# A change to a kernel

A Trainium2 kernel in raw Bass. Each change is traced through the code before it is run; then its result is given, and at the end why.

## The inputs

From the reference program:

~~~python
D_MODEL = 1024
BATCH = 1
SEQ = 256
DEPTH = 2
HEAD_DIM = 64
N_FOX = 6
N_DSA = 5
N_SB = 5
N_IDX_HEADS = 8
IDX_DIM = 64
TOPK_MAX = 256
N_MEM = 256
N_CA_HEADS = 4
CA_HEAD_DIM = 128
D_FF = 2816
ROPE_THETA = 10000.0
Q_BLOCK = 128
NORM_EPS = 1e-6
N_BRANCH = 3
HALF_STEP = 0.5
FGATE_BIAS_OFFSET = 3.0
FOX_W = N_FOX * HEAD_DIM
DSA_W = N_DSA * HEAD_DIM
SB_W = N_SB * HEAD_DIM
CA_W = N_CA_HEADS * CA_HEAD_DIM
IN_SPLITS = (3 * FOX_W, N_FOX, 3 * DSA_W, N_IDX_HEADS * IDX_DIM, IDX_DIM, N_IDX_HEADS, 3 * SB_W, N_BRANCH * D_MODEL)
D_IN = 3 * FOX_W + N_FOX + 3 * DSA_W + N_IDX_HEADS * IDX_DIM + IDX_DIM + N_IDX_HEADS + 3 * SB_W + N_BRANCH * D_MODEL
MIX_WIDTH = D_MODEL
SSD_HEADS = 8
SSD_HEAD_DIM = 64
SSD_INNER = SSD_HEADS * SSD_HEAD_DIM
SSD_GROUPS = 2
SSD_STATE = 128
SSD_CONV = 4
SSD_CHUNK = 256
SSD_XBC = SSD_INNER + 2 * SSD_GROUPS * SSD_STATE
SC_HEADS = 4
SC_HEAD_DIM = 64
SC_WIDTH = SC_HEADS * SC_HEAD_DIM
SC_CONV = 3
NSA_HEADS = 4
NSA_HEAD_DIM = 64
def setup_inputs(seed=0):
    out = dict(first_inputs(seed))
    for name, value in second_inputs(seed + 1).items():
        if name != "x":
            out[name + "_2"] = value
    return out
def setup_inputs(seed=0):
    import zlib
    import numpy as np
    out = dict(_drawn_inputs(seed))
    spreads = {}
    factors = {'ca_norm': 6.855,
     'mem_norm': 6.093,
     'ssd_d_2': 5.052,
     'ssd_norm_w_2': 3.205,
     'cmp_k_pos_2': 64.0,
     'cmp_v_pos_2': 28.475,
     'ffn_norm_w_2': 3.147,
     'ffn_conv_b_2': 3.199,
     'final_norm_w_2': 8.691,
     'ffn2_norm': 3.374}
    for name, (base, spread) in spreads.items():
        noise = np.random.default_rng([zlib.crc32(name.encode()), seed]).standard_normal(out[name].shape)
        drawn = base * np.exp(spread * noise) if base else spread * noise
        out[name] = jnp.asarray(drawn.astype(out[name].dtype))
    for name, factor in factors.items():
        out[name] = (out[name] * factor).astype(out[name].dtype)
    return out
~~~

## The kernel

This version passes the check below. Parts that the changes do not touch are left out, as marked.

~~~python
import numpy as np
import concourse.bass as bass
from concourse import mybir
import itertools
from contextlib import ExitStack
F32 = mybir.dt.float32
I32 = mybir.dt.int32
ALU = mybir.AluOpType
ACT = mybir.ActivationFunctionType
AX = mybir.AxisListType
P = 128
D = 1024
S = 256
T = S // P
C = D // P
# ... lines 16 to 19 left out
CA_H, CA_W = 4, 512
# ... lines 21 to 95 left out
    def value(self, name):
        return self.n.get(name, 0)
class Banks:
# ... lines 99 to 112 left out
        b, _ = self.queue.pop(0)
# ... lines 114 to 126 left out
    def set_free(self, queue):
        self.count(len(self.queue))
        self.queue = queue
# ... lines 130 to 132 left out
    def released(self, name="dve_released"):
        return self.n.value(name) + sum(r == name for _, r in self.queue)
def build(nc, io, out, plan, found):
    const_at, _ = constants()
    n_const = sum(w for _, w in const_at.values())
    ctx = ExitStack()
    with ctx:
        ctx.enter_context(nc.allow_non_contiguous_dma(reason="a few broadcast vectors"))
        def sb(name, shape, dt=F32):
            return ctx.enter_context(nc.sbuf_tensor(name, shape, dt))
# ... lines 143 to 145 left out
        hT = sb("hT", [P, C, S])
# ... lines 147 to 151 left out
        work = sb("work", [P, 7680])
# ... lines 153 to 165 left out
        dmask = sb("dmask", [P, T, S])
        bank = [ctx.enter_context(nc.psum_tensor(f"bank{i}", [P, 512], F32)) for i in range(8)]
# ... lines 168 to 173 left out
        class Carve:
            def __init__(self, t, at=0):
                self.t, self.at = t, at
            def __call__(self, *dims):
                w = int(np.prod(dims))
                v = self.t[:, self.at:self.at + w]
                self.at += w
                assert self.at <= self.t.shape[1]
                if len(dims) == 2:
                    return v.rearrange("p (a b) -> p a b", b=dims[1])
                if len(dims) == 3:
                    return v.rearrange("p (a b c) -> p a b c", b=dims[1], c=dims[2])
                return v
        cw = Carve(work)
        guT = cw(22, S)
        cw = Carve(work)
# ... lines 190 to 192 left out
        cw = Carve(work)
        zS, lS, lbS, LS = (cw(N_SB, TRI) for _ in range(4))
        cw = Carve(work)
        csc, cpT = cw(T, CA_H, S), cw(CA_H, T * S)
        cw = Carve(work)
        hsT = cw(C, S)
        memG = ixs
        cw = Carve(work)
# ... lines 201 to 209 left out
        cw = Carve(work)
        mixer_sums = [cw(4, 512) for _ in range(2)] + [oT.rearrange("p (a b) s -> p a (b s)", b=2)]
        ca = Carve(arena)
        cqT, ckT, cv, coT = ca(CA_H, S), ca(CA_H, S), ca(T, CA_W), ca(CA_H, S)
# ... lines 214 to 222 left out
        g3 = gates[:, :, :].rearrange("p a b -> p (a b)")
        cg = Carve(g3)
        mT, cbT, xdt, zE = cg(SSD_H, TRI), cg(2, TRI), cg(T, SSD_W), cg(4, S)
        cg = Carve(g3)
# ... lines 227 to 232 left out
        ca = Carve(arena, 3 * 4 * 512)
        mem_rows, mem_sq = ca(T, D), ca(T, D)
        ang = mem_sq.rearrange("p t (f s) -> p t f s", s=S)[:, :, 0:2, :]
# ... lines 236 to 241 stand in the diff
        ms, rstd, nhalf = cs_(2), cs_(2), cs_(2)
        ms2, rstd2, gg = cs_(2), cs_(2), cs_(C)
# ... lines 244 to 254 left out
        sem = {name: ctx.enter_context(nc.semaphore(name)) for name in (
            [f"weights_in{r}" for r in range(RING)]
            + ["ident_in", "x_in0", "x_in1", "consts_in",
# ... lines 258 to 279 left out
               "sums_made", "pair_read", "pair_staged", "product_done", "snapped", "t_ready", "tg_ready", "turn_done", "turn_kept",
               "halves_turned", "turned_used", "keys_turned", "keys_doubled",
               "rstd2_done", "up_moved",
# ... lines 283 to 289 stand in the diff
               "operand_ready",
               "pool_ready",
               "sin_in", "sin_out",
# ... lines 293 to 295 left out
        def seen(engine, kind):
            i = seen_at.get((engine, kind), 0)
            seen_at[engine, kind] = i + 1
            return bank[where[kind][i]]
        def whole(name, o, count):
            return [(name, i, [(o + P * i, P)]) for i in range(count)]
        FQ, FK, IQ = whole("fq", O_FQ, 3), whole("fk", O_FK, 3), whole("iq", O_IQ, 4)
        DQ, DK, SQ, SK = (whole(name, o, 2) for name, o in (("dq", O_DQ), ("dk", O_DK), ("sq", O_SQ), ("sk", O_SK)))
        DSQ = ("dsq", 2, [(O_DQ + 2 * P, HD), (O_SQ + 2 * P, HD)])
        DSK = ("dsk", 2, [(O_DK + 2 * P, HD), (O_SK + 2 * P, HD)])
        FIRST1 = FQ + FK[0:1]
        GATES = whole("gate", O_G, 24)
        IK = ("ik", 0, [(O_IK, HD), (O_IK, HD)])
        PAIRS1 = (list(zip(IQ, FK[1:3] + SQ)) + list(zip(DQ, SK)) + [tuple(DK), (DSQ, DSK), (IK, GATES[0])]
# ... lines 310 to 327 left out
        TOK2 = [(Z_DT, 8, 0), (Z_VS, HD, 8), (Z_VW, HD, 8 + HD), (Z_NG, 12, 8 + 2 * HD)]
        EARLY = 4
        EARLY_S = 2
# ... lines 331 to 336 stand in the diff
        ORDER2 = (0, 1, 21) + tuple(range(2, 21))
        EARLY2 = 3
        LOADS2 = (0, 1, 3, 2) + tuple(range(4, 22))
# ... lines 340 to 361 left out
        def blocks_up(r):
            w = ring[r][:, :].rearrange("p (c n) -> p c n", n=S)
            return w[:, 0:4, 0:P], w[:, 4:8, 0:P], w[:, 0:4, P:S], w[:, 4:8, P:S]
# ... lines 365 to 367 left out
        def sums_of(i, n_, js, place=sums):
            return [place[i % 3][:, k, 0:js * n_].rearrange("p (j n) -> p j n", n=n_) for k in range(4)]
        def staged(q, j):
            return b4[:, 2 * j + q % 2, :]
        sum_slots = []
# ... lines 373 to 375 left out
        class Loader:
# ... lines 377 to 385 left out
            def cols(self, w, l, parts, used_by):
                r = self.slot(used_by)
                v = ring[r][:, :].rearrange("p (c n) -> p c n", n=S)
                for a, o, width in parts:
                    self.sp.dma_start(v[:, :, a:a + width], w[l, :, o:o + width].rearrange("(c p) n -> p c n", p=P))\
                        .then_inc(sem[f"weights_in{r}"], 16)
            def down(self, w, l, rows, order=None):
                slots = -(-rows // (2 * P))
# ... lines 394 to 449 left out
        def _(sp):
            n = Counts()
            ld = Loader(sp, n)
# ... lines 453 to 463 left out
            for l in range(DEPTH):
# ... lines 465 to 477 left out
                for m in range(0, C, 2):
                    r = ld.slot(("proj_done", 6))
                    v = ring[r][:, :].rearrange("p (m k n) -> p m k n", m=2, k=C)
                    for j in range(2):
                        cols_ = slice((m + j) * P, (m + j + 1) * P)
                        for k0, w, k_n in ((0, "w_fox_out", 3), (3, "w_dsa_out", 2), (5, "w_sb_out", 2)):
                            sp.dma_start(v[:, j, k0:k0 + k_n, :],
                                         io[w][l, 0:k_n * P, cols_].rearrange("(k p) n -> p k n", p=P))\
                              .then_inc(sem[f"weights_in{r}"], 16)
                        for p0, w in ((0, "w_dsa_out"), (HD, "w_sb_out")):
                            sp.dma_start(v[p0:p0 + HD, j, 7, :], io[w][l, 2 * P:2 * P + HD, cols_])\
# ... lines 489 to 498 stand in the diff
                ld.ffn_s(io["ffn2_w_gu"], io["ffn2_w_down"], l)
            for l in range(DEPTH):
                for tiles in SLOTS2A:
                    ld.cols(io["w_in_2"], l, tile_parts(tiles), ("proj_done", len(tiles)))
                ld.cols(io["w_in_2"], l, tok_parts(TOK2), ("proj_done", T))
# ... lines 504 to 527 left out
        class Slots:
            def __init__(self, n):
                self.n, self.g = n, 0
            def next(self, loads):
                r = self.g % RING
                self.g += 1
                name = f"weights_in{r}"
                self.r, self.loaded = r, (name, self.n(name, 16 * loads))
                return ring[r][:, :], (sem[name], self.loaded[1])
# ... lines 537 to 541 left out
        def _(pe):
            n = Counts()
            banks = Banks(n, where)
            slots = Slots(n)
            def free(kind, releaser="dve_released"):
                last = banks.oldest()
                if last:
                    pe.wait_ge(sem[last[0]], last[1])
                return bank[banks.take(kind, releaser)]
            def acc(m):
                return bank[4 + m // 2][:, (m % 2) * S:(m % 2 + 1) * S]
            def up(b, view, a, width, src, first=False, tile=None):
                for k in range(C):
                    if tile is not None and k == C // 2:
                        norm_step(tile - 0.5)
                    if first and k % 2 == 0:
                        pe.wait_ge(sem["xg_ready"], n("xg_ready"))
                    c = chunk_order[0][k] if first else k
                    mm = pe.matmul(b[0:width, 0:S], view[:, c, a:a + width], src[:, c, :],
                                   start=(k == 0), stop=(k == C - 1))
                return mm
# ... lines 563 to 568 left out
            def norm_step(tile):
                two = two_norms[0]
                sums_at, factors_at = (0.5 if late[0] else 0), (1.5 if two else 1)
                if x_turned[0]:
                    sums_at, factors_at = 1, 1.5
                if tile == sums_at:
                    if x_turned[0]:
                        pe.wait_ge(sem["x_kept"], 4)
                    pe.wait_ge(sem["sums_ready"], n("sums_ready"))
                    for src, a in ((hT, 0), (a4, T)) if two else ((hT, 0),):
                        for t in range(T):
                            mm = pe.matmul(bank[4][:, a + t:a + t + 1], src[:, 0, t * P:(t + 1) * P], ones[:, 0:1],
                                           start=True, stop=True)
                    if x_turned[0]:
                        pe.wait_ge(sem["rows1_in"], 16 * 6)
                        mm = pe.transpose(bank[4][:, S:S + P], rows1[:, :], ident)
                    mm.then_inc(sem["mean_summed"], 1)
                elif tile == factors_at:
                    if two:
                        n("rstd_done", 2)
                        pe.wait_ge(sem["rstd2_done"], n("rstd2_done"))
                    else:
                        pe.wait_ge(sem["rstd_done"], n("rstd_done"))
                    for src, a in ((rstd, 0), (rstd2, S)) if two else ((rstd, 0),):
                        for t in range(T):
                            mm = pe.matmul(bank[5][:, a + t * P:a + (t + 1) * P], src[:, t:t + 1].to_broadcast([P, P]),
                                           ident, start=True, stop=True)
                    mm.then_inc(sem["rstd_spread"], 1)
                    two_norms[0] = late[0] = x_turned[0] = False
# ... lines 598 to 600 left out
            def h_known():
                pe.wait_ge(sem["h_ready"], n("h_ready", 2))
            class Down:
# ... lines 604 to 613 left out
                def load(self, s):
                    view, loaded = slots.next(2 if self.rows(2 * s + 1) < P else 1)
# ... lines 616 to 653 left out
                        up(b, view, j * P, P, xg, first=(k == 0), tile=k).then_inc(sem["proj_done"], 1)
                        norm_step(k)
                pe.wait_ge(sem["t_ready"], n("t_ready"))
# ... lines 657 to 665 left out
                    pe.wait_ge(sem["sums_made"], i + 1)
                    if q == 1:
                        pe.wait_ge(sem["dve_released"], first_read)
                    if q >= 2:
                        pe.wait_ge(sem["pair_read"], pairs_read + q - 1)
# ... lines 671 to 718 left out
                        pe.wait_ge(sem["mem_scaled"], n("mem_scaled"))
# ... lines 720 to 769 left out
                pe.wait_ge(sem["t_ready"], n("t_ready"))
# ... lines 771 to 773 left out
                        pe.wait_ge(sem["dve_released"], tiles_read - 2 * EARLY_S + (1 if i == 1 else 2))
# ... lines 775 to 782 left out
                    pe.wait_ge(sem["sums_made"], i + 1)
# ... lines 784 to 798 left out
            def products(seven, snap0, bank_read=None):
                for i, (a, b_, out_, snap, start) in enumerate(seven):
                    if bank_read:
                        bank_read(i)
                    if snap:
                        pe.wait_ge(sem["snapped"], snap0 + snap)
                    for c in range(4):
                        mm = pe.matmul(out_, a[:, c, :], b_[:, c, :], start=(start and c == 0), stop=(c == 3),
                                       skip_group_check=True)
                    mm.then_inc(sem["product_done"], 1)
# ... lines 809 to 821 left out
                pe.wait_ge(sem["t_ready"], n("t_ready"))
# ... lines 823 to 833 left out
                    pe.wait_ge(sem["sums_made"], i + 1)
                    if q == 1:
                        pe.wait_ge(sem["dve_released"], banks.released())
                    if q >= 2:
                        pe.wait_ge(sem["gate_ready"], gate0 + EARLY2 + q - 1)
                        pe.wait_ge(sem["snapped"], snap0 + 5 * (q - 1))
# ... lines 840 to 846 left out
                    pe.wait_ge(sem["snapped"], snap0 + 5 * (last_ - tiles))
# ... lines 848 to 866 left out
                        pe.wait_ge(sem["sums_made"], i + 1)
# ... lines 868 to 944 left out
            def attention1():
                pe.wait_ge(sem["dve_released"], banks.released() - T)
# ... lines 947 to 1014 left out
                for m in range(C):
                    if m == C - 2:
                        wide = banks.narrow()
                    if m % 2 == 0:
                        view, loaded = slots.next(10)
                        view = view.rearrange("p (m k n) -> p m k n", m=2, k=C)
                        pe.wait_ge(*loaded)
# ... lines 1022 to 1025 left out
                    mm.then_inc(sem["proj_done"], 1)
                    if m == 0:
                        pe.wait_ge(sem["dve_released"], outputs_kept)
# ... lines 1029 to 1034 left out
                          .then_inc(sem["proj_done"], 1)
                merged = n.value("operand_ready")
                b11, b12, b21, b22 = hsT[:, 0:4, 0:P], hsT[:, 0:4, P:S], hsT[:, 4:8, 0:P], hsT[:, 4:8, P:S]
                t1, t2, t3, t4 = merged_t
                all_merged, pairs_read = n("t_ready", 2), n.value("pair_read")
                for last_ in wide:
                    pe.wait_ge(sem[last_[0]], last_[1])
                for q in range(4):
                    slots.next(1)
                    a11, a12, a21, a22 = blocks_up(slots.r)
                    i = len(sum_slots)
                    s1, s2, s3, s4 = sums_of(i, P, 4)
                    ra, rb, rc = (bank[k][:, 0:P] for k in SETS[1 - q % 2])
                    pe.wait_ge(sem["sums_made"], i + 1)
                    if q == 0:
                        pe.wait_ge(sem["operand_ready"], merged + 7)
                    if q >= 2:
                        pe.wait_ge(sem["pair_read"], pairs_read + q - 1)
                    snap0 = n.value("snapped")
                    for a, b_, out_, snap, steps, ends in (
# ... lines 1055 to 1058 left out
                        if q == 0 and snap in (1, 3):
                            pe.wait_ge(sem["t_ready"], all_merged - 1 if snap == 1 else all_merged)
                        if snap:
                            pe.wait_ge(sem["snapped"], snap0 + snap)
# ... lines 1063 to 1066 left out
                            mm.then_inc(sem["product_done"], 1)
                    n("snapped", 4)
                    sum_slots.append((slots.loaded, ("product_done", n("product_done", 7)), (slots.r, None, sums)))
                all_read = n("pair_read", 4)
                banks.set_free([(0, None), (1, None), (2, ("pair_read", all_read)), (3, ("pair_read", all_read))])
                chunk_order[0] = tuple(range(C))
# ... lines 1073 to 1098 stand in the diff
                            h = 2 * i + j
                            mm = pe.matmul(b[:, j * S:(j + 1) * S], cqT[:, h, t * P:(t + 1) * P], ckT[:, h, :],
                                           start=True, stop=True)
                        mm.then_inc(sem["attn_done"], 1)
                for j in range(2):
                    tokens(1, 2 * P, memG, "gate_done", "act_released")
# ... lines 1105 to 1120 left out
                weighed = banks.released() - CA_H
                down(coT, CA_H, lambda k: (sem["dve_released"], weighed + k + 1))
            def mixer2():
                def tiles_of(slots_, kind="proj_done", releaser="dve_released", between=None):
                    for tiles in slots_:
                        view, loaded = slots.next(len(tile_parts(tiles)))
                        view = view.rearrange("p (c n) -> p c n", n=S)
                        pe.wait_ge(*loaded)
# ... lines 1129 to 1160 left out
                pe.wait_ge(sem["dve_released"], banks.released() - 2)
# ... lines 1162 to 1171 left out
                for half in range(2):
                    view, loaded = slots.next(2)
                    view = view.rearrange("p (j n) -> p j n", n=P)
                    pe.wait_ge(*loaded)
# ... lines 1176 to 1201 left out
                pe.wait_ge(sem["dve_released"], banks.released() - 2)
# ... lines 1203 to 1338 left out
        def _(act):
# ... lines 1340 to 1357 left out
                        act.wait_ge(sem["product_done"], p0 + product)
                        act.activation(snaps[q % 2][:, k, :], src_, ACT.Copy).then_inc(sem["snapped"], 1)
# ... lines 1360 to 1388 left out
                        act.wait_ge(sem["proj_done"], done)
# ... lines 1390 to 1416 left out
                        act.wait_ge(sem["product_done"], p0 + product)
                        act.activation(snaps[q % 2][:, k, :], src_, ACT.Copy, scale=SCALE1.get(names[j], 1.0))\
                           .then_inc(sem["snapped"], 1)
# ... lines 1420 to 1425 left out
            def not_read(tiles):
                n("proj_done", tiles)
                for _ in range(tiles):
                    seen("act", "proj_done")
# ... lines 1430 to 1464 left out
                        act.wait_ge(sem["product_done"], p0 + product)
                        act.activation(keep[:, k, :], src, ACT.Copy).then_inc(sem["snapped"], 1)
# ... lines 1467 to 1470 left out
            def ffn2_s(l):
# ... lines 1472 to 1502 left out
                for p in range(EARLY2, len(ORDER2) + 1):
                    q = p - EARLY2
                    ra, _, rc = (bank[k][:, 0:P] for k in SETS[1 - q % 2])
                    keep = snaps[p % 2]
# ... lines 1507 to 1509 left out
                            act.wait_ge(sem["product_done"], p0 + product)
                            act.activation(keep[:, k, :], src, ACT.Copy).then_inc(sem["snapped"], 1)
# ... lines 1512 to 1525 left out
                    if p < len(ORDER2):
                        act.wait_ge(sem["product_done"], p0 + 7)
                        act.activation(b4[:, p % 4, 0:P], ra, ACT.Copy).then_inc(sem["snapped"], 1)
                        act.drain()
                        n("product_done", 7)
            def mem_squares(f):
                if f in (5, 6):
                    t = f - 5
                    act.wait_ge(sem["mem_in"], 16)
                    act.activation(mem_sq[:, t, :], mem_rows[:, t, :], ACT.Square, accum_out=mem_ss[:, t:t + 1])\
                       .then_inc(sem["mem_squared"], 1)
# ... lines 1537 to 1576 left out
            for k in range(4):
                act.wait_ge(sem["x_ready"], n("x_ready"))
                b = bank[4 + k][:, :].rearrange("p (c s) -> p c s", s=S)
                act.activation(hT[:, 2 * k:2 * k + 2, :], b, ACT.Square).then_inc(sem["sq_done"], 1)
                act.activation(xT[:, 2 * k:2 * k + 2, :], b, ACT.Copy).then_inc(sem["x_kept"], 1)
            for l in range(DEPTH):
# ... lines 1583 to 1606 left out
                for i in range(N_FOX // 2):
                    act.wait_ge(sem["attn_done"], n("attn_done"))
                    act.activation(oT[:, i, :], seen("act", "attn_done")[:, 0:S], ACT.Copy)\
                       .then_inc(sem["act_released"], 1)
                gate_tiles(18, 2)
                for t in range(T):
# ... lines 1613 to 1625 stand in the diff
                    for t in range(T):
                        act.wait_ge(sem["gate_done"], n("gate_done"))
                        act.activation(cv[:, t, 2 * P * j:2 * P * (j + 1)], seen("act", "gate_done")[:, 0:2 * P],
                                       ACT.Copy).then_inc(sem["act_released"], 1)
                turned(cpT, range(CA_H), T * S)
# ... lines 1631 to 1633 left out
            for l in range(DEPTH):
# ... lines 1635 to 1637 left out
                act.activation(kwT[0:HD, 0, :], kwT[HD:P, 0, :], ACT.Copy).then_inc(sem["keys_doubled"], 1)
# ... lines 1639 to 1644 left out
                act.activation(cmpG, seen("act", "cmp_tile")[:, 0:P], ACT.Copy).then_inc(sem["act_released"], 1)
# ... lines 1646 to 1669 left out
            for half in range(2):
                act.wait_ge(sem["attn_done"], len(tiles) - 2 + 2 * half)
                src = bank[tiles[-3 + 2 * half]][:, :].rearrange("p (a n) -> p a n", n=S)
                act.activation(out_rows[:, 1, :].rearrange("p (a h n) -> p a h n", h=2, n=S)[:, :, half, :], src,
                               ACT.Copy, scale=rstd[:, 1:2]).then_inc(sem["out_scaled"], 1)
# ... lines 1675 to 1677 left out
        def _(pool):
            n = Counts()
            def power(dst, src, w, done="rstd_done"):
                pool.wait_ge(sem["ms_done"], n("ms_done"))
                pool.tensor_tensor(dst, src, nhalf[:, 0:1].to_broadcast([P, w]), ALU.pow).then_inc(sem[done], 1)
# ... lines 1683 to 1693 left out
            def turned_sum(j):
                b11, b12, b21, b22 = guT[:, 2 * j, 0:P], guT[:, 2 * j, P:S], guT[:, 2 * j + 1, 0:P], guT[:, 2 * j + 1, P:S]
                t1, t2, t3, t4 = (Tg[:, j, k, :] for k in range(4))
                pool.tensor_tensor(t1, b12, b11, ALU.subtract)
                pool.tensor_tensor(t3, b22, b12, ALU.subtract)
                pool.drain()
# ... lines 1700 to 1705 stand in the diff
                    turned_sum(j)
                    n("snapped", 4 * (N_F - early) if j == N_J - 1 else 0)
            for l in range(DEPTH):
                power(rstd[:, :], ms[:, :], 2)
                if l == 0:
                    load_memory()
                turned_sums(range(4))
# ... lines 1713 to 1720 stand in the diff
            power(ms2[:, :], ms[:, :], 2)
            def ffn2_s(l):
                gu0, snap0 = n.value("gu_ready"), n.value("snapped")
# ... lines 1724 to 1733 left out
                for p in range(EARLY2, len(ORDER2)):
                    q = p - EARLY2
                    pool.wait_ge(sem["snapped"], snap0 + 5 * q + 4)
                    keep = snaps[p % 2]
# ... lines 1738 to 1758 left out
        def _(v):
# ... lines 1760 to 1764 left out
            def tt(out_, a, b, op):
                return v.tensor_tensor(out_, a, b, op)
# ... lines 1767 to 1777 left out
            def boundary(kind, gained, scale=1.0):
# ... lines 1779 to 1798 left out
                tt(hT[:, 0, :], hT[:, 0, :], hT[:, 1, :], ALU.add).then_inc(sem["sums_ready"], 1)
            def two_factors():
# ... lines 1801 to 1806 left out
                ts(ms[:, :], rstd2[:, :], 1.0 / D, EPS, ALU.mult, ALU.add).then_inc(sem["ms_done"], 1)
# ... lines 1808 to 1813 left out
            def row_means():
                v.wait_ge(sem["mean_summed"], n("mean_summed"))
                ts(ms[:, :], bank[4][:, 0:T], 1.0 / D, EPS, ALU.mult, ALU.add).then_inc(sem["ms_done"], 1)
            def row_factors(between=None):
                row_means()
                if between:
                    between()
                v.wait_ge(sem["rstd_spread"], n("rstd_spread"))
                v.tensor_copy(rbc[:, :], bank[5][:, 0:S])
                v.drain()
            def normed(factors=row_factors):
                factors()
                for k in range(2):
                    tt(hT[:, 4 * k:4 * k + 4, :], xg[:, 4 * k:4 * k + 4, :], spread(4), ALU.mult)\
                        .then_inc(sem["h_ready"], 1)
# ... lines 1829 to 1856 left out
            def mem_work(f):
                if f == 8:
                    v.wait_ge(sem["mem_squared"], n("mem_squared", T))
# ... lines 1860 to 1862 left out
                if f in (10, 11):
                    t = f - 10
                    if t == 0:
                        v.wait_ge(sem["mem_rstd_done"], n("mem_rstd_done"))
                    ins = ts(mem_rows[:, t, :], mem_rows[:, t, :], mem_rstd[:, t:t + 1], None, ALU.mult)
                    if t == T - 1:
                        ins.then_inc(sem["mem_scaled"], 1)
                if 14 <= f < 18:
# ... lines 1871 to 1874 left out
                    if k == 3:
                        v.drain().then_inc(sem["mem_ready"], 1)
# ... lines 1877 to 1886 left out
            def make_sums():
                i = made[0]
                made[0] += 1
                loaded, _, (r, js, place) = sum_slots[i]
                if i >= 3:
                    v.wait_ge(sem[sum_slots[i - 3][1][0]], sum_slots[i - 3][1][1])
                v.wait_ge(sem[loaded[0]], loaded[1])
                a11, a12, a21, a22 = blocks_up(r) if js is None else blocks_down(r, js)
                s1, s2, s3, s4 = sums_of(i, P, 4, place) if js is None else sums_of(i, S, js, place)
                tt(s1, a21, a22, ALU.add)
                tt(s3, a11, a21, ALU.subtract)
                v.drain()
# ... lines 1899 to 1910 stand in the diff
                tt(t2, b22, t1, ALU.subtract)
                v.drain()
                tt(t4, b21, t2, ALU.subtract).then_inc(sem["t_ready"], 1)
            def last_gains():
                v.tensor_copy(gains[:, 16:96], bank[4][:, S + 16:S + 96])
            def ffn_s(between=None, early_=EARLY_S):
# ... lines 1917 to 1920 left out
                        .then_inc(sem["dve_released"], 1)
# ... lines 1922 to 1924 left out
                        .then_inc(sem["dve_released"], 1)
# ... lines 1926 to 1949 left out
                for f in range(early_, N_F):
                    j = f % 4
                    ra, rb, rc = (bank[k][:, 0:P] for k in SETS[f % 2])
                    keep = snaps[f % 2]
                    p0, k0 = n.value("product_done"), n.value("snapped")
                    v.wait_ge(sem["snapped"], k0 + 3)
                    v.wait_ge(sem["product_done"], p0 + 4)
                    tt(a4[:, j, P:S], keep[:, 2, :], rc, ALU.add)
                    v.wait_ge(sem["product_done"], p0 + 6)
                    tt(a4[:, j, 0:P], keep[:, 0, :], rb, ALU.add).then_inc(sem["gate_ready"], 1)
                    make_sums()
                    v.wait_ge(sem["snapped"], k0 + 4)
# ... lines 1962 to 1965 left out
                    v.wait_ge(sem["product_done"], p0 + 7)
                    tt(guT[:, f, 0:P], e4[:, j, 0:P], ra, ALU.mult).then_inc(sem["gu_ready"], 1)
# ... lines 1968 to 1971 left out
            def boundary_s(kind, gained, scale, rope=False, alone=False, last_products=None):
# ... lines 1973 to 1982 left out
                def half(p):
                    def product(where_, part):
# ... lines 1985 to 2050 left out
                        .then_inc(sem["dve_released"], 1)
# ... lines 2052 to 2055 left out
                            .then_inc(sem["dve_released"], 1)
# ... lines 2057 to 2089 left out
                    v.wait_ge(sem["snapped"], k0 + 3)
                    v.wait_ge(sem["product_done"], p0 + 4)
                    tt(a4[:, j, P:S], keep[:, 2, :], rc, ALU.add)
                    v.wait_ge(sem["product_done"], p0 + 6)
# ... lines 2094 to 2112 left out
                    ins.then_inc(sem["dve_released"], 1)
# ... lines 2114 to 2123 left out
                    v.wait_ge(sem["proj_done"], n("proj_done"))
                    stt(DEST1[name][:, i, :], seen("dve", "proj_done")[:, 0:S], SCALE1.get(name, 1.0), rbc[:, :],
                        ALU.mult, ALU.mult).then_inc(sem["dve_released"], 1)
# ... lines 2127 to 2148 left out
                    v.wait_ge(sem["snapped"], k0 + 3)
                    v.wait_ge(sem["product_done"], p0 + 4)
# ... lines 2151 to 2154 left out
                    v.wait_ge(sem["product_done"], p0 + 6)
# ... lines 2156 to 2158 left out
                    v.wait_ge(sem["snapped"], k0 + 4)
                    tt(d1[:, P:S], keep[:, 3, :], keep[:, 1, :], ALU.add)
                    v.wait_ge(sem["product_done"], p0 + 7)
                    ts(d1[:, 0:P], ra, s1, None, ALU.mult).then_inc(sem["pair_read"], 1)
# ... lines 2163 to 2170 left out
                        v.wait_ge(sem["proj_done"], n("proj_done"))
# ... lines 2172 to 2176 left out
                        ins.then_inc(sem["dve_released"], 1)
# ... lines 2178 to 2193 left out
                    v.tensor_copy(d[p0:p1, :], b[p0:p1, 0:S]).then_inc(sem["dve_released"], 1)
# ... lines 2195 to 2202 left out
                 .then_inc(sem["dve_released"], 1)
            def masked(p):
                return p.rearrange("p h (a b) -> p h a b", b=P)[:, :, 0:3:2, :]
            def mixer1(l):
# ... lines 2207 to 2237 left out
                        .then_inc(sem["dve_released"], 1)
# ... lines 2239 to 2253 left out
                        ins.then_inc(sem["dve_released"], 1)
# ... lines 2255 to 2263 left out
                            .then_inc(sem["dve_released"], 1)
# ... lines 2265 to 2301 left out
                            .then_inc(sem["dve_released"], 1)
# ... lines 2303 to 2310 left out
                    over_sum(sc[:, t, 0:N_DSA, 0:w], t, N_DSA, w)
                    v.drain()
                v.drain().then_inc(sem["operand_ready"], 1)
# ... lines 2314 to 2319 stand in the diff
                        tt(a4[:, k, :], gates[:, C * k + m, :], seen("dve", "proj_done")[:, 0:S], ALU.mult)\
                            .then_inc(sem["dve_released"], 1)
                    v.drain()
# ... lines 2323 to 2326 left out
                    t1, t2, t3, t4 = (t_[:, m % 4, :] for t_ in merged_t)
                    if m < 4:
                        tt(t1, hsT[:, m, P:S], hsT[:, m, 0:P], ALU.subtract)
                    else:
                        ins = tt(t2, hsT[:, m, P:S], t1, ALU.subtract)
                        if m == C - 1:
                            ins.then_inc(sem["t_ready"], 1)
# ... lines 2334 to 2336 left out
                        if m == C - 1:
                            ins.then_inc(sem["t_ready"], 1)
                    if m in (2, 4):
                        make_sums()
            def out1(gained):
                for q in range(4):
                    ra, rb, rc = (bank[k][:, 0:P] for k in SETS[1 - q % 2])
# ... lines 2344 to 2351 stand in the diff
                    tt(hi[1], hi[1], keep[:, 1, :], ALU.add)
                    v.drain()
                    v.wait_ge(sem["product_done"], p0 + 4)
                    tt(lo[1], lo[1], rc, ALU.add)
                    v.wait_ge(sem["snapped"], k0 + 4)
                    tt(hi[1], hi[1], keep[:, 3, :], ALU.add)
                    v.wait_ge(sem["product_done"], p0 + 6)
# ... lines 2359 to 2361 left out
                    v.wait_ge(sem["product_done"], p0 + 7)
                    tt(hi[0], hi[0], ra, ALU.add).then_inc(sem["pair_read"], 1)
# ... lines 2364 to 2367 left out
                    n("snapped", 4)
                    if q:
                        add_squares(q - 1)
# ... lines 2371 to 2383 stand in the diff
                        ts(csc[:, t, 2 * i:2 * i + 2, :], seen("dve", "attn_done")[:, :].rearrange("p (h k) -> p h k", h=2),
                           P ** -0.5, None, ALU.mult).then_inc(sem["dve_released"], 1)
                v.drain()
                for t in range(T):
                    less_max(csc[:, t, :, :], t, CA_H, S)
# ... lines 2389 to 2423 left out
                    ins.then_inc(sem["dve_released"], 1)
                def tiles_of(slots_):
                    for name, i, _ in itertools.chain(*slots_):
                        v.wait_ge(sem["proj_done"], n("proj_done"))
# ... lines 2428 to 2436 left out
                    v.wait_ge(sem["proj_done"], n("proj_done"))
# ... lines 2438 to 2463 left out
                                .then_inc(sem["dve_released"], 1)
# ... lines 2465 to 2486 left out
                v.tensor_copy(hid[:, :, :], b[:, 0:32].rearrange("p (i n) -> p i n", n=16)).then_inc(sem["dve_released"], 1)
# ... lines 2488 to 2505 left out
                v.tensor_copy(vcs[0:N_CMP, :], b[0:N_CMP, 16:16 + HD]).then_inc(sem["dve_released"], 1)
# ... lines 2507 to 2513 left out
                        .then_inc(sem["dve_released"], 1)
# ... lines 2515 to 2525 left out
                    ins.then_inc(sem["dve_released"], 1)
# ... lines 2527 to 2537 left out
                       lfn[:, t, :].unsqueeze(2).to_broadcast([P, SSD_H, HD]), ALU.mult).then_inc(sem["dve_released"], 1)
# ... lines 2539 to 2564 left out
                        ALU.mult, ALU.add).then_inc(sem["dve_released"], 1)
# ... lines 2566 to 2592 left out
                    .then_inc(sem["dve_released"], 1)
# ... lines 2594 to 2654 left out
    for _ in range(2):
# ... lines 2656 to 2664 left out
~~~

## The check

Each version is built for the chip and then run in the instruction-level simulator with its race detector on. The run must end, and the outputs must be finite and agree with the reference within bounds. A version can fail by a data race, a semaphore race, a deadlock, NaN or inf, wrong values, a read of memory that it has not written, or a refusal by the build. The simulator fills memory that was never written with NaN and refuses most reads of bytes that still belong to an earlier tile.

## Change 1, to the kernel above

~~~diff
--- before.py
+++ after.py
@@ -236,6 +236,10 @@
         trn = mem_sq.rearrange("p t (f s) -> p t f s", s=S)[:, :, 2:4, :]
         posf = ca(S)
         merged_t = [t_[:, a:a + 2, :].rearrange("p a (b s) -> p (a b) s", s=P) for t_ in (b4, e4) for a in (0, 2)]
+        cw = Carve(work, T * CA_H * S)
+        memory_t = [cw(4, P) for _ in range(4)]
+        cg = Carve(g3)
+        mem_sums = [cg(4, 512) for _ in range(3)]
         Th = work[:, 22 * S:22 * S + 2048].rearrange("p (i c s) -> p i c s", i=4, s=P)
         snaps = [t_[:, :, :].rearrange("p a b -> p (a b)").rearrange("p (i s) -> p i s", s=P) for t_ in (dmask, topw)]
         cs_ = Carve(small)
@@ -283,7 +287,7 @@
                "h_ready",
                "gate_sigmoid",
                "gate_ready",
-               "mem_squared", "mem_rstd_done", "mem_scaled", "mem_ready", "memg_ready",
+               "mem_squared", "mem_rstd_done", "mem_scaled", "mem_ready", "memg_ready", "memt_ready", "weighed",
                "softplus_in", "softplus_out",
                "exp_in", "exp_out",
                "sigmoid_in", "sigmoid_out",
@@ -331,6 +335,7 @@
         EARLY_FIRST = 3
         N_F = D_FF // P
         SETS = ((4, 3, 2), (5, 6, 7))
+        MEM_SETS = ((6, 3, 7), (0, 2, 1), (4, 2, 5), (6, 3, 7))
         PASS = ((0,), (1, 2), (3, 4), (5, 6), (7, 8), (9, 10))
         PASS2 = ((0,), (1, 2), (3, 4), (5, 6), (7, 8), (9,))
         ALONE = ((20, P), (21, D_FF2 % P))
@@ -489,10 +494,9 @@
                               .then_inc(sem[f"weights_in{r}"], 16)
                 for q in range(4):
                     ld.cols(io["w_out"], l, [(0, 2 * P * q, 2 * P)], ("product_done", 7))
-                for j in range(2):
-                    ld.cols(io["ca_w_kv"], l, [(0, 2 * P * j, 2 * P)], ("proj_done", 2))
-                for j in range(2):
-                    ld.cols(io["ca_w_q"], l, [(0, 2 * P * j, 2 * P)], ("proj_done", 2))
+                for w in ("ca_w_kv", "ca_w_q"):
+                    for j in range(2):
+                        ld.cols(io[w], l, [(0, 2 * P * j, 2 * P)], ("product_done", 7))
                 for j in range(2):
                     ld.cols(io["ca_w_kv"], l, [(0, CA_W + 2 * P * j, 2 * P)], ("gate_done", 2))
                 ld.down(io["ca_w_o"], l, CA_W)
@@ -1073,26 +1077,40 @@
                 n("operand_ready", C)
             def memory():
                 pe.wait_ge(sem["memg_ready"], n("memg_ready"))
-                for j in range(2):
-                    view, loaded = slots.next(1)
-                    view = view.rearrange("p (c n) -> p c n", n=S)
-                    pe.wait_ge(*loaded)
-                    for i in range(2):
-                        b = free("proj_done")
-                        up(b, view, i * P, P, memG).then_inc(sem["proj_done"], 1)
-                        norm_step(2 * j + i)
+                pe.wait_ge(sem["memt_ready"], n("memt_ready"))
+                read0 = n.value("pair_read")
+                for q in range(4):
+                    src, (t1, t2, t3, t4) = (memG, memory_t) if q < 2 else (hT, merged_t)
+                    b11, b12, b21, b22 = src[:, 0:4, 0:P], src[:, 0:4, P:S], src[:, 4:8, 0:P], src[:, 4:8, P:S]
+                    slots.next(1)
+                    a11, a12, a21, a22 = blocks_up(slots.r)
+                    i = len(sum_slots)
+                    s1, s2, s3, s4 = sums_of(i, P, 4, mem_sums)
+                    ra, rb, rc = (bank[k][:, 0:P] for k in MEM_SETS[q])
+                    def ahead(k):
+                        if q == 0 and k == 4:
+                            norm_step(0)
+                        if q == 0 and k == 5:
+                            pe.wait_ge(sem["pair_read"], read0)
+                        if q == 1 and k == 0:
+                            norm_step(1)
+                        if q == 2 and k == 0:
+                            pe.wait_ge(sem["t_ready"], n("t_ready"))
+                        if q == 2 and k == 5:
+                            pe.wait_ge(sem["pair_read"], read0 + 2)
+                    pe.wait_ge(sem["sums_made"], i + 1)
+                    if q == 0:
+                        pe.wait_ge(sem["pair_read"], read0 - 1)
+                    products(((a11, b11, ra, 0, True), (s1, t1, rc, 0, True), (s2, t2, ra, 1, False),
+                              (s4, b22, rc, 2, False), (s3, t3, ra, 3, False), (a12, b21, rb, 0, True),
+                              (a22, t4, ra, 4, False)), n.value("snapped"), ahead)
+                    n("snapped", 4)
+                    sum_slots.append((slots.loaded, ("product_done", n("product_done", 7)), (slots.r, None, mem_sums)))
                 n("xg_ready", 4)
-                h_known()
-                for j in range(2):
-                    view, loaded = slots.next(1)
-                    view = view.rearrange("p (c n) -> p c n", n=S)
-                    pe.wait_ge(*loaded)
-                    for i in range(2):
-                        b = free("proj_done")
-                        up(b, view, i * P, P, hT).then_inc(sem["proj_done"], 1)
-                queries = banks.released()
+                all_read = n("pair_read", 4)
+                banks.set_free([(0, None), (1, None), (2, ("pair_read", all_read - 1)), (3, ("pair_read", all_read))])
                 for i in range(2):
-                    pe.wait_ge(sem["dve_released"], queries - 2 + 2 * i)
+                    pe.wait_ge(sem["pair_read"], all_read - 1 + i)
                     for t in range(T):
                         b = free("attn_done")
                         for j in range(2):
@@ -1613,13 +1631,20 @@
                     exps_less_max(sc, t, N_DSA, P * (t + 1))
                 gate_tiles(20, 4)
                 turned(pT, range(N_DSA), TRI)
-                not_read(3 * C + 2 * CA_H)
+                not_read(3 * C)
                 if l == 0:
                     act.wait_ge(sem["mem_ready"], n("mem_ready"))
                 for c in range(C):
                     ins = act.activation(memG[:, c, :], memN[:, c, :], ACT.Copy, scale=gain("mem", l, c))
                 ins.then_inc(sem["memg_ready"], 1)
                 out1()
+                for q in range(4):
+                    ra, _, rc = (bank[k][:, 0:P] for k in MEM_SETS[q])
+                    p0 = n.value("product_done")
+                    for k, (product, src_) in enumerate(((1, ra), (2, rc), (3, ra), (5, ra))):
+                        act.wait_ge(sem["product_done"], p0 + product)
+                        act.activation(snaps[q % 2][:, k, :], src_, ACT.Copy).then_inc(sem["snapped"], 1)
+                    n("product_done", 7)
                 for t in range(T):
                     exps_less_max(csc, t, CA_H, S)
                 for j in range(2):
@@ -1700,6 +1725,17 @@
                 pool.tensor_tensor(t2, b22, t1, ALU.subtract)
                 pool.drain()
                 pool.tensor_tensor(t4, b21, t2, ALU.subtract).then_inc(sem["tg_ready"], 1)
+            def memory_sums():
+                t1, t2, t3, t4 = memory_t
+                b11, b12, b21, b22 = memG[:, 0:4, 0:P], memG[:, 0:4, P:S], memG[:, 4:8, 0:P], memG[:, 4:8, P:S]
+                pool.wait_ge(sem["weighed"], n("weighed"))
+                pool.wait_ge(sem["memg_ready"], n("memg_ready"))
+                pool.tensor_tensor(t1, b12, b11, ALU.subtract)
+                pool.tensor_tensor(t3, b22, b12, ALU.subtract)
+                pool.drain()
+                pool.tensor_tensor(t2, b22, t1, ALU.subtract)
+                pool.drain()
+                pool.tensor_tensor(t4, b21, t2, ALU.subtract).then_inc(sem["memt_ready"], 1)
             def turned_sums(js, early=EARLY_S):
                 for j in js:
                     pool.wait_ge(sem["gu_ready"], n("gu_ready", 2))
@@ -1713,8 +1749,10 @@
                 if l == 0:
                     power(mem_rstd[:, :], mem_ms[:, :], 2, "mem_rstd_done")
                 turned_sums(range(4, N_J), EARLY_S if l else EARLY_FIRST)
-                n("snapped", 4 * (len(PAIRS1) + 4))
-                for _ in range(3):
+                n("snapped", 4 * (len(PAIRS1) + 8))
+                power(rstd[:, :], ms[:, :], 2)
+                memory_sums()
+                for _ in range(2):
                     power(rstd[:, :], ms[:, :], 2)
                 turned_sums(range(N_J))
             power(rstd[:, :], ms[:, :], 2)
@@ -1899,12 +1937,12 @@
                 tt(s2, s1, a11, ALU.subtract)
                 v.drain()
                 tt(s4, a12, s2, ALU.subtract).then_inc(sem["sums_made"], 1)
-            def turn_h():
+            def turn_h(ts_=[Th[:, k, :, :] for k in range(4)]):
                 for k in range(2):
                     tt(hT[:, 4 * k:4 * k + 4, :], xg[:, 4 * k:4 * k + 4, :], spread(4), ALU.mult)
                 v.drain()
                 b11, b12, b21, b22 = hT[:, 0:4, 0:P], hT[:, 0:4, P:S], hT[:, 4:8, 0:P], hT[:, 4:8, P:S]
-                t1, t2, t3, t4 = (Th[:, k, :, :] for k in range(4))
+                t1, t2, t3, t4 = ts_
                 tt(t1, b12, b11, ALU.subtract)
                 tt(t3, b22, b12, ALU.subtract)
                 v.drain()
@@ -2314,6 +2352,7 @@
                 v.wait_ge(sem["act_released"], n("act_released", 15 + N_FOX + 3))
                 n("act_released", N_DSA)
                 outputs(lambda i: oT[:, (3, 4, 7)[i], :], 3, (0, HD))
+                v.drain().then_inc(sem["weighed"], 1)
                 for m in range(C):
                     for k in range(3):
                         v.wait_ge(sem["proj_done"], n("proj_done"))
@@ -2344,8 +2383,7 @@
                     keep = snaps[q % 2]
                     p0, k0 = n.value("product_done"), n.value("snapped")
                     lo, hi = ([xT[:, 2 * q + j, P * t:P * (t + 1)] for t in range(T)] for j in range(2))
-                    if q < 2:
-                        make_sums()
+                    make_sums()
                     v.wait_ge(sem["snapped"], k0 + 3)
                     tt(lo[0], lo[0], keep[:, 0, :], ALU.add)
                     tt(lo[1], lo[1], keep[:, 2, :], ALU.add)
@@ -2371,13 +2409,29 @@
                 add_squares(3)
                 tt(hT[:, 0, :], hT[:, 0, :], hT[:, 1, :], ALU.add).then_inc(sem["sums_ready"], 1)
             def memory():
-                normed()
-                for h in range(CA_H):
-                    v.wait_ge(sem["proj_done"], n("proj_done"))
-                    v.tensor_copy(ckT[:, h, :], seen("dve", "proj_done")[:, 0:S]).then_inc(sem["dve_released"], 1)
-                for h in range(CA_H):
-                    v.wait_ge(sem["proj_done"], n("proj_done"))
-                    v.tensor_copy(cqT[:, h, :], seen("dve", "proj_done")[:, 0:S]).then_inc(sem["dve_released"], 1)
+                def pair(q):
+                    ra, rb, rc = (bank[k][:, 0:P] for k in MEM_SETS[q])
+                    keep = snaps[q % 2]
+                    d0, d1 = ((ckT, cqT)[q // 2][:, 2 * (q % 2) + j, :] for j in range(2))
+                    p0, k0 = n.value("product_done"), n.value("snapped")
+                    v.wait_ge(sem["snapped"], k0 + 3)
+                    v.wait_ge(sem["product_done"], p0 + 4)
+                    tt(d0[:, P:S], keep[:, 2, :], rc, ALU.add)
+                    v.wait_ge(sem["product_done"], p0 + 6)
+                    tt(d0[:, 0:P], keep[:, 0, :], rb, ALU.add)
+                    v.wait_ge(sem["snapped"], k0 + 4)
+                    tt(d1[:, P:S], keep[:, 3, :], keep[:, 1, :], ALU.add)
+                    v.wait_ge(sem["product_done"], p0 + 7)
+                    v.tensor_copy(d1[:, 0:P], ra).then_inc(sem["pair_read"], 1)
+                    n("product_done", 7)
+                    n("snapped", 4)
+                row_factors(make_sums)
+                turn_h(merged_t)
+                pair(0)
+                pair(1)
+                make_sums()
+                pair(2)
+                pair(3)
                 for i in range(2):
                     for t in range(T):
                         v.wait_ge(sem["attn_done"], n("attn_done"))
~~~

### Trace

1. Hunks in order.
 - Views: `memory_t` is four (4,128) views in `work` from column T*CA_H*S = 2048; `mem_sums` is three (4,512) views in `g3`.
 - Semaphores: `memt_ready` and `weighed`.
 - Constant: `MEM_SETS` names banks (ra, rb, rc) for four passes.
 - SP: key and query weight loads are now freed by `("product_done", 7)`.
 - PE `memory`: 16 projection tiles become four passes of seven products, with inserted waits, then a new `set_free`.
 - ACT: `not_read(3 * C)`, and four snaps per pass into `snaps[q % 2]`.
 - Pool: `memory_sums`, a new skip count on `snapped`, and the powers reordered.
 - DVE: `turn_h` takes its destination; a `weighed` drain is added; `out1` makes sums for every q; `memory` is rewritten around `pair(q)`.

2. Space. `memory_t` takes 4*512 = 2048 columns, so 2048..4096 of 7680. `mem_sums` takes 3*2048 = 6144 columns, and `gates` holds 24 tiles of 256 = 6144. Both fit.

3. Does `memory_t` hit live data? `hsT` is 0..2048 and `csc` is 0..2048; `cpT` is 2048..4096. `cpT` is written from softmaxed `csc`, after the attention that needs all four passes. The Pool write waits `weighed`, a DVE drain issued after `outputs(...)` has read the results that PE made from the earlier weights. Of the printed views, the suspicion closes on `pool.wait_ge(sem["weighed"], n("weighed"))`. Lines 201 to 209 are left out.

4. Does `mem_sums` overwrite gates still needed? The gate reads `tt(a4[:, k, :], gates[:, C * k + m, :], ...)` are on DVE in the merge, and `make_sums` for these slots runs on DVE in `out1` at q = 2 and 3. A whole `out1` pass with PE waits lies between. Closed.

5. Sum order. The merge makes out sums 0 and 1; `out1` q = 0..3 makes out 2, out 3, memory 0, memory 1. `row_factors(make_sums)` makes memory 2, and the call after `pair(1)` makes memory 3. Memory 3 reuses memory 0's slot modulo 3 and waits on `sum_slots[i - 3]`, memory 0's seventh product. Memory 2 waits for `out1` q = 3, already issued by PE. No cycle arises.

6. Pool order. The powers between the FFNs are for the mixer norm, the memory norm and the second FFN's norm. The new order is power, `memory_sums`, then two powers. PE needs `memt_ready` before pass 0 and issues `norm_step(0)` in pass 0 at k = 4, so the second power comes after `memory_sums` on both sides. `weighed` and `memg_ready` are raised before `out1`. All Pool operands are SBUF views, so no PSUM rule is broken. `4 * (len(PAIRS1) + 8)` counts four `out1` and four memory passes of four snaps each.

7. Banks. `out1` uses (5,6,7) for even q and (4,3,2) for odd q. Let R be `read0`, the `pair_read` value after `out1`.
 - Pass 0 uses ra=6, rc=7, last read by `out1` q = 2; the wait is `read0 - 1`. rb=3 starts at k = 5, after the wait for R.
 - `norm_step(0)` writes bank 4 after `sums_ready`, which DVE raises after its last `out1` read. `norm_step(1)` writes bank 5, already free.
 - Pass 1 uses 0, 2, 1; bank 2 is free at R, and so are 0 and 1, which DVE last read in the merge, before `out1`.
 - Pass 2 uses ra=4, rc=5 after `t_ready`, hence after DVE read the means and `rbc`; rb=2 waits R+2 at k = 5, after `pair(1)`.
 - Pass 3 uses 6, 7, 3, all read by `pair(0)`, and follows R+2.
 The banks close.

8. Operands of passes 2 and 3. `turn_h(merged_t)` writes `hT` and the `b4`/`e4` views. PE's `out1` reads of these ended before DVE's last `p0 + 7` wait. PE starts pass 2 only after `pe.wait_ge(sem["t_ready"], n("t_ready"))`. DVE writes `ckT` in `arena`, where the old sums appear to live, only after `out1` ended. Removed `h_ready` increments pair with the removed `h_known()`.

9. Snap buffers, the other resource shared by passes q and q+2. ACT writes `snaps[q % 2][:, k, :]` after `act.wait_ge(sem["product_done"], p0 + product)`; DVE reads `keep = snaps[q % 2]` in `pair(q)`.
 - Pass 0, snaps[0]: last read in `out1` q = 2. PE waited R-1 before any product. Ordered.
 - Pass 1, snaps[1]: last read in `out1` q = 3. PE waited R in pass 0 at k = 5. Ordered.
 - Pass 2, snaps[0]: last read by `pair(0)`, which raises `pair_read` to R+1. Which wait covers that before pass 2's first product?

10. PE waits ahead of pass 2's first product: `sums_made` for memory 2, raised inside `row_factors`, and `t_ready`, raised at the end of `turn_h`. Both precede `pair(0)` in `row_factors(make_sums)`, `turn_h(merged_t)`, `pair(0)`. The first `pair_read` wait of pass 2 is `if q == 2 and k == 5`. Before it, products 0 to 4 are issued, and completions 1, 2, 3 and 5 each release an ACT snap into snaps[0] slots 0, 1, 2, 3. The in-product waits are on `snapped`, which ACT raises itself.

11. Could ACT be held otherwise? In its memory loop the only wait is on `product_done`; no `pair_read` or other DVE semaphore occurs. After `t_ready`, DVE is still to read `keep[:, 2, :]`, then `keep[:, 0, :]`, then `keep[:, 3, :]` and `keep[:, 1, :]` in `pair(0)`. ACT's write of `snaps[0][:, 0, :]` follows pass 2's product 1, which follows `t_ready`, not those reads. The Trainium skill's overview says engines run in parallel and synchronize only through semaphores, so nothing orders this write after the read.

12. Does it resolve for slot 3? The fourth snap follows product 5 in completion count, the one at k = 4, also before the k = 5 wait. So all four slots of snaps[0] are exposed. DVE is likely to read slot 0 early, since PE must first run four matmuls, so the values may come out right; the missing order remains. `out1` shows what the scheme uses: for q >= 2, PE waits `pairs_read + q - 1` before the first product.

13. Pass 3, snaps[1]: last read by `pair(1)`, covered by R+2 in pass 2 at k = 5. Ordered, so the gap is in pass 2 alone.

14. Remaining places. `set_free` hands out 0 and 1 with None; attention waits `all_read - 1 + i`, R+3 then R+4, after `pair(1)` read banks 0 and 1. `not_read` drops 2*CA_H = 8, matching the sixteen removed tiles less the sums ACT no longer skips: the old memory had 4 key and 4 query tiles, 8 in all. So the "sixteen" of step 1 is corrected to eight, and the counts agree.

15. Weighing. No deadlock, space or legality fault was found. One fault stands on every schedule as a missing order: ACT's pass-2 snaps overwrite snaps[0] with no order against `pair(0)`'s reads on DVE. The race detector should report it in layer 0's memory step. Forecast: a data race in SBUF, in `dmask`, the tensor behind snaps[0].

Verdict before the run: it fails with a data race (chance of passing: 9 in 100).

### Result

The version failed with a data race.

~~~text
RaceCondition: Single-core race (core 0)
WRITE(dmask) without proper synchronization with prior op READ(dmask) which is DVE instruction #717, but this WRITE is only synchronized with DVE instructions through #715.
Prior Instruction I-16651 : DVE TensorTensor wait:S[product_done]>=258 out=[dt.float32@arena_set+1024:[[11100, 128], [1, 128]]] in=[dt.float32@dmask_set:[[512, 128], [1, 128]], dt.float32@bank3_set:[[512, 128], [1, 128]]] op=AluOpType.add 
Current Instruction I-12197 : ACT Activation wait:S[product_done]>=267 out=[dt.float32@dmask_set:[[512, 128], [1, 128]]] in=[dt.float32@bank4_set:[[512, 128], [1, 128]], 0, 1, 0] func=ActivationFunctionType.Copy  update:S[snapped]++1
~~~

## Trying a fix

Steps 9 to 12 found it. DVE #717, waiting for 258, is `pair(0)`'s read of `keep[:, 0, :]` with bank 3; ACT's wait for 267 is pass 2's first snap from bank 4. Pass 2 lacks pass 0's leading wait: it needs `read0 + 1`.

~~~diff
--- before.py
+++ after.py
@@ -1100,6 +1100,6 @@
                             pe.wait_ge(sem["pair_read"], read0 + 2)
                     pe.wait_ge(sem["sums_made"], i + 1)
-                    if q == 0:
-                        pe.wait_ge(sem["pair_read"], read0 - 1)
+                    if q in (0, 2):
+                        pe.wait_ge(sem["pair_read"], read0 + q - 1)
                     products(((a11, b11, ra, 0, True), (s1, t1, rc, 0, True), (s2, t2, ra, 1, False),
                               (s4, b22, rc, 2, False), (s3, t3, ra, 3, False), (a12, b21, rb, 0, True),
~~~

At q = 2 PE now waits for `pair(0)`'s last instruction before any product, so each ACT snap into snaps[0] follows the four reads. Passes 1 and 3 keep their waits at k = 5 of the pass before. `pair(0)` needs only pass 0's products and the norm steps of passes 0 and 1, so no cycle arises. No count changes. The remaining risk is a hidden fault in a left-out view of `work`, `g3` or `arena`. Chance of passing: 85 in 100.

The patched version passed the check.

The run confirms that the added order removes the reported race and that nothing else fails; the patched version was not run on a chip. The patch cures the fault. It gives up the overlap of pass 2's first products with `pair(0)`. The forecast's "needs only pass 0's products and the norm steps" is too narrow: `pair(0)` also waits for ACT's snaps, and `make_sums` ahead of it waits for memory 2's weights.

## Why change 1 failed

The rule, which the message applies to this pair, is that one engine's write needs synchronization with another engine's prior read of the same bytes. Before the change `memory` used no snaps: DVE copied each tile straight from its bank, and PE took a bank again only after the wait in `free`.

A chip is exposed too: the architecture page of the Trainium skill says that engines synchronize only through semaphores.

The trace in hindsight. The forecast was right. Steps 9 to 12 decided it, naming the buffer, the pass and the reader before the run. Step 1 is false in "16 projection tiles become four passes": two loops of 2 by 2 give 8. Step 14 corrects that, but its own "matching the sixteen removed tiles less the sums" is false as well: the removed `2 * CA_H` is 8 and equals the 8 removed tiles outright. Step 3 leaves part of `work` to left-out lines, and step 8's "appear to live" is a guess about `arena`. Step 8 is also wrong to count `hT` among what PE reads in `out1`: the printed operands there are `hsT` and `merged_t`. PE's last read of `hT` before `turn_h` is in `norm_step(0)`, after `out1`, and DVE's wait on `mean_summed` in `row_means` orders that read before the write. The run of the patched version gives no sign against either.

To carry over. When passes alternate between two snapshot buffers, check that a wait on the reader's release precedes the first write of pass q + 2; a wait placed at a later product for a bank comes too late for the snapshots of earlier products.
